# A change to a kernel

A Trainium2 kernel in raw Bass. Each change is traced through the code before it is run; then its result is given, and at the end why.

## The inputs

From the reference program:

~~~python
D_MODEL = 1024
BATCH = 1
SEQ = 256
DEPTH = 2
CTX_LEN = 256
GRID_W = 64
HEAD_DIM = 64
ROPE_THETA = 10000.0
EPS = 1e-6
NEG_INF = -1e30
D_FF = 2816
N_BRANCH = 4
BRANCH_W = 256
WA_Q_HEADS = 4
WA_KV_HEADS = 2
WA_WINDOW = 128
WA_BLOCK = 128
NA_HEADS = 4
NA_ROWS = 8
NA_COLS = 16
NA_QCOLS = 16
NA_KCOLS = 32
GA_Q_HEADS = 4
GA_KV_HEADS = 2
GA_BLOCK = 128
SSM_HEADS = 4
SSM_HEAD_DIM = 64
SSM_GROUPS = 2
SSM_STATE = 128
SSM_CONV = 5
SSM_CHUNK = 128
SSM_INNER = SSM_HEADS * SSM_HEAD_DIM
SSM_CONV_CH = SSM_INNER + 2 * SSM_GROUPS * SSM_STATE
IN_SIZES = (WA_Q_HEADS * HEAD_DIM, WA_KV_HEADS * HEAD_DIM, WA_KV_HEADS * HEAD_DIM,
            NA_HEADS * HEAD_DIM, NA_HEADS * HEAD_DIM, NA_HEADS * HEAD_DIM,
            GA_Q_HEADS * HEAD_DIM, GA_KV_HEADS * HEAD_DIM, GA_KV_HEADS * HEAD_DIM,
            SSM_INNER, SSM_CONV_CH, 2 * SSM_HEADS,
            N_BRANCH * D_MODEL)
kernel_name = 'hybrid_flow_backbone'
~~~

The reference program's inputs, by name, type and shape:

~~~text
x: float32 [1, 256, 1024]
c: float32 [1, 1024]
ctx: float32 [1, 256, 1024]
c_ctx: float32 [1024]
w_mod: float32 [2, 1024, 9216]
b_mod: float32 [2, 9216]
norm_ffn1: float32 [2, 1024]
ffn1_w_gate: float32 [2, 1024, 2816]
ffn1_w_up: float32 [2, 1024, 2816]
ffn1_w_down: float32 [2, 2816, 1024]
norm_mix: float32 [2, 1024]
w_in: float32 [2, 1024, 6920]
b_gate: float32 [2, 4096]
attn_sink: float32 [2, 4]
na_rpb: float32 [2, 4, 15, 31]
qk_norm_q: float32 [2, 64]
qk_norm_k: float32 [2, 64]
ssm_conv_w: float32 [2, 5, 768]
ssm_conv_b: float32 [2, 768]
ssm_dt_bias: float32 [2, 2, 4]
ssm_a_log: float32 [2, 2, 4]
ssm_d: float32 [2, 4]
ssm_norm: float32 [2, 256]
w_branch: float32 [2, 4, 256, 1024]
w_out: float32 [2, 1024, 1024]
norm_ffn2: float32 [2, 1024]
ffn2_w_gate: float32 [2, 1024, 2816]
ffn2_w_up: float32 [2, 1024, 2816]
ffn2_w_down: float32 [2, 2816, 1024]
final_norm: float32 [1024]
~~~

## The kernel

This version passes the check below. Parts that the changes do not touch are left out, as marked.

~~~python
from contextlib import ExitStack
import numpy as np
import concourse.bass as bass
from concourse import mybir
F32 = mybir.dt.float32
F32R = mybir.dt.float32r
ALU = mybir.AluOpType
ACT = mybir.ActivationFunctionType
AX_X = mybir.AxisListType.X
P = 128
LAYERS = 2
D = 1024
DC = D // P
LAT, CTX = 256, 256
TOK = LAT + CTX
FF = 2816
HD = 64
# ... lines 18 to 20 left out
SCALE = HD ** -0.5
# ... lines 22 to 26 left out
MOD_CHUNKS = 9 * DC
AQ, AK, AV, BQ, BK, BV, CQ, CK, CV, Z, XS, SB_, SC_ = 0, 2, 3, 4, 6, 8, 10, 12, 13, 14, 16, 18, 20
# ... lines 29 to 42 left out
V_BMOD, V_NORM, V_BGATE = 0, 72, 96
V_CONVW, V_CONVB, V_SNORM, V_QG, V_KG, V_FIN = 0, 30, 36, 38, 39, 40
PACK2 = 48
CONST_COLS = {}
# ... lines 47 to 57 left out
        lo, hi = CONST_COLS[name]
# ... lines 59 to 93 left out
class Signal:
# ... lines 95 to 97 left out
    def done(self, ins, step=None):
        ins.then_inc(self.sem, self.by)
        self.count += self.by
        self.values[self.name, step] = self.count
    def mark(self, step):
        self.values[self.name, step] = self.count
    def wait(self, eng, step):
        eng.wait_ge(self.sem, self.values.get((self.name, step), self.by))
class Unit:
    def __init__(self, kind, rows, dmas):
# ... lines 108 to 121 stand in the diff
    units, first = [], {}
    def stage(name, n, kind, rows, dmas=1):
        first[name] = len(units)
        units.extend(Unit(kind, rows, dmas) for _ in range(n))
    for l in range(LAYERS):
        if l == 0:
            stage("mod", MOD_FIRST, "mod", DC)
        for ffn in (1, 2):
            if ffn == 2:
                stage(("in", l), IN_CHUNKS, "product", DC)
                stage(("gates", l), EARLY, "product", DC)
                for d in range(DC):
# ... lines 134 to 147 stand in the diff
        count[unit.slot] += 16 * unit.dmas
        unit.loaded = count[unit.slot]
        unit.product = products
        products += unit.kind == "product"
    return units, first
def build(nc, values, x, c, ctx_tokens, c_ctx, w_mod, b_mod, norm_ffn1, ffn1_w_gate, ffn1_w_up, ffn1_w_down,
# ... lines 154 to 156 left out
    units, first = plan_units()
    product_units = [u for u, unit in enumerate(units) if unit.kind == "product"]
    ffn_weights = {1: (ffn1_w_gate, ffn1_w_up, ffn1_w_down), 2: (ffn2_w_gate, ffn2_w_up, ffn2_w_down)}
    with ExitStack() as ctx:
        def sb(name, shape, dt=F32, where=ctx):
            return where.enter_context(nc.sbuf_tensor(name, shape, dt))
        def signal(name, by=1):
            return Signal(nc, ctx, name, values, by)
        X = sb("X", [P, DC, TOK])
        h_hi = sb("h_hi", [P, DC, TOK], F32R)
        h_lo = sb("h_lo", [P, DC, TOK], F32R)
        raw = [sb(f"raw{s}", [P, SLOT_ROWS, P]) for s in range(SLOTS)]
        w_hi = [sb(f"w_hi{s}", [P, SLOT_ROWS, P], F32R) for s in range(2)]
        w_lo = [sb(f"w_lo{s}", [P, SLOT_ROWS, P], F32R) for s in range(2)]
# ... lines 171 to 177 left out
        mod = sb("mod", [P, MOD_CHUNKS, 2])
        gain = sb("gain", [P, 3, DC, 2])
        rstd = sb("rstd", [P, TOK])
        wa = sb("wa", [P, 2, TOK])
        wb = sb("wb", [P, 2, TOK])
# ... lines 183 to 191 left out
        gatev = sb("gatev", [P, 3, DC, 2])
# ... lines 193 to 206 left out
            inner_hi = sb("inner_hi", [P, 8, TOK], F32R, region)
            inner_lo = sb("inner_lo", [P, 8, TOK], F32R, region)
        with ExitStack() as region:
            Q = sb("Q", [P, 8, TOK], F32, region)
# ... lines 211 to 228 left out
        bank = [ctx.enter_context(nc.psum_tensor(f"bank{b}", [P, TOK], F32)) for b in range(8)]
        def const(name):
            lo, hi = CONST_COLS[name]
            return cst[:, lo:hi]
# ... lines 233 to 235 left out
        unit_done = ctx.enter_context(nc.semaphore("unit_done"))
        hi_made = ctx.enter_context(nc.semaphore("hi_made"))
        lo_made = ctx.enter_context(nc.semaphore("lo_made"))
        hi_used = ctx.enter_context(nc.semaphore("hi_used"))
# ... lines 240 to 243 left out
        added = ctx.enter_context(nc.semaphore("added"))
# ... lines 245 to 257 left out
        start_copied = signal("start_copied")
        cond_ready = signal("cond_ready")
# ... lines 260 to 265 stand in the diff
        h_hi_made = signal("h_hi_made")
        h_made = signal("h_made")
# ... lines 268 to 356 left out
        def streams(n):
            return range(n // LAT)
        inner_first = {}
        n_inner = 0
        for l in range(LAYERS):
            for ffn in (1, 2):
                for part, (_, n) in enumerate(PARTS):
                    inner_first[l, ffn, part] = n_inner
                    n_inner += n
        add_first = {}
        n_add = 0
# ... lines 368 to 378 stand in the diff
            if name == "out":
                return (l, 2), tokens(l, "ffn2")
            if name == (2, 2):
# ... lines 382 to 387 stand in the diff
            if name == (1, 2) and d == TURN_AT:
                return [(l, "rest")]
            return [(l + 1, "in")] if name == (2, 2) and d == TURN_AT and l + 1 < LAYERS else []
        @block.sync
        def _(sp):
            def columns(w, l, col, rows=None, row0=0):
                v = w[l].rearrange("(c p) n -> p c n", p=P)
                if rows is not None:
                    v = v[:, row0:row0 + rows, :]
                return v[:, :, bass.ds(col, P)]
            def load(u, i, per, *sources):
                unit = units[u]
                if u >= SLOTS or not isinstance(i, int):
                    old = units[u - SLOTS + per[0]]
                    if old.kind == "mod":
                        sp.wait_ge(unit_done, u - SLOTS + 1 + i * per[0])
                    else:
                        sp.wait_ge(lo_made, old.product - per[1] + 1 + i * per[1])
                for rows, src in sources:
                    sp.dma_start(raw[unit.slot][:, rows[0]:rows[1], :], src).then_inc(loaded[unit.slot], 16)
            def stage(u0, n, source):
                for j in range(SLOTS):
                    load(u0 + j, 0, (0, 0), *source(j))
                turns = (n - SLOTS) // SLOTS
                if turns > 0:
                    with sp.Fori(1, turns + 1) as i:
                        for j in range(SLOTS):
                            load(u0 + j, i, (SLOTS, SLOTS), *source(i * SLOTS + j))
                for j in range(SLOTS * (turns + 1), n):
                    load(u0 + j, 0, (0, 0), *source(j))
            cond_loads.done(sp.dma_start(cond_in[0:DC, :], c.rearrange("a (r c) -> (a r) c", c=P)))
            cond_loads.done(sp.dma_start(cond_in[DC:2 * DC, :], c_ctx.rearrange("(r c) -> r c", c=P)), "all")
            for l in range(LAYERS):
                if l == 0:
                    stage(first["mod"], MOD_FIRST, lambda j: [((0, DC), columns(w_mod, 0, j * P))])
                for ffn in (1, 2):
                    wg, wu, wd = ffn_weights[ffn]
                    if ffn == 2:
# ... lines 426 to 431 left out
                        for d in range(DC):
                            if d + AHEAD < DC:
# ... lines 434 to 440 stand in the diff
                        ahead = extra[2] if extra else 0
                        step = 1 + ahead
                        def turn_loads(i, per):
                            for j in range(4):
                                for q in range(ahead):
                                    load(u0 + step * j + q, i, per, ((0, DC), columns(
                                        w_mod, extra[0], i * (4 * ahead * P) + (extra[1] + ahead * j + q) * P)))
                                load(u0 + step * j + step - 1, i, per,
                                     ((0, DC), columns((wg, wu)[j % 2], l, i * (2 * P) + (c0 + j // 2) * P)))
# ... lines 450 to 456 stand in the diff
            out_stored.wait(sp, 1)
        def split_hi(act, n, i=0, per=(0, 0)):
# ... lines 459 to 462 left out
            if n >= 2:
                act.wait_ge(hi_used, n - 1 + i * per[1])
                act.wait_ge(lo_made, n - 1 + i * per[1])
            act.activation(w_hi[n % 2][:, 0:unit.rows, :], raw[unit.slot][:, 0:unit.rows, :], ACT.Copy).then_inc(hi_made, 1)
        def split_lo(dve, n, i=0, per=(0, 0)):
# ... lines 468 to 471 left out
            if n >= 2:
                dve.wait_ge(unit_done, product_units[n - 2] + 1 + i * per[0])
            dve.tensor_tensor(w_lo[n % 2][:, 0:unit.rows, :], raw[unit.slot][:, 0:unit.rows, :],
                              w_hi[n % 2][:, 0:unit.rows, :].bitcast(F32), ALU.subtract).then_inc(lo_made, 1)
# ... lines 476 to 482 left out
        def at(u0, j, i, step=1):
# ... lines 484 to 489 left out
        for key in sorted(MOD_AT):
# ... lines 491 to 496 left out
        def _(pe):
            def product(u, i, per, *terms):
                unit = units[u]
                s = unit.product % 2
                pe.wait_ge(hi_made, unit.product + 1 + i * per[1])
                for psum, row0, rows, rhs, before in terms:
                    for k in range(rows):
                        if before:
                            before(k)
                        hi, lo = rhs(k)
                        pe.matmul(psum, w_hi[s][:, row0 + k, :], hi, start=(k == 0), stop=False)
                        mm = pe.matmul(psum, w_hi[s][:, row0 + k, :], lo, start=False, stop=False)
                mm.then_inc(hi_used, 1)
                pe.wait_ge(lo_made, unit.product + 1 + i * per[1])
                for psum, row0, rows, rhs, _ in terms:
                    for k in range(rows):
                        mm = pe.matmul(psum, w_lo[s][:, row0 + k, :], rhs(k)[0], start=False, stop=(k == rows - 1))
                mm.then_inc(unit_done, 1)
# ... lines 515 to 529 left out
            def branch_product(l, d, n):
# ... lines 531 to 534 left out
                pe.wait_ge(lo_made, unit.product + 1)
                if d > 0 and d != 6:
                    merged.wait(pe, (l, d - 1 if d < 7 else 5))
                for k in range(4):
                    psum = branch_bank(d, k)[:, 0:n]
# ... lines 540 to 545 left out
                    if k == 3:
                        mm.then_inc(hi_used, 1)
# ... lines 548 to 550 left out
                        branch_done.done(mm, (l, d, k))
                mm.then_inc(unit_done, 1)
# ... lines 553 to 583 stand in the diff
                if j == 0 and m is not None:
                    pe.wait_ge(mod_copied, m)
                for k in range(DC):
                    rows = slice(32 * (k % 4), 32 * (k % 4) + 32)
                    mm = pe.matmul(bank[7][rows, j * P:(j + 1) * P], cact[:, k, :], raw[unit.slot][:, k, :],
                                   start=(k < 4), stop=(k >= 4))
                mm.then_inc(unit_done, 1)
            def turn_modulation(l, portion):
                mod_loads.wait(pe, (l, portion))
                r0, r1, _, _ = PORTIONS[l, portion]
# ... lines 594 to 600 left out
            def up(l, ffn, part, n):
# ... lines 602 to 607 left out
                def body(i):
                    start = 0
                    if part == 0 and isinstance(i, int) and i == 0:
# ... lines 611 to 613 left out
                        for j in range(2):
                            pe.wait_ge(silu_done if j == 0 else inner_made, c0)
# ... lines 616 to 618 left out
                    for j in range(start, 4):
# ... lines 620 to 623 left out
                        if not (isinstance(i, int) and i == 0):
                            read = silu_done if j % 2 == 0 else inner_made
                            pe.wait_ge(read, i * 2 + (c0 + j // 2 - 1))
                        product(*at(u0, j, i, step), (bank[j][:, 0:n], 0, DC, h_rhs(n), None))
                turns(pe, PARTS[part][1] // 2, body)
            def between(l, name, d):
# ... lines 630 to 645 stand in the diff
                if step == "qk":
                    n = in_tokens(l, NORMED[i])
                    if i > 0:
                        act_read.wait(pe, (l, "qk", i - 1))
                    squares.wait(pe, (l, "qk", i))
# ... lines 651 to 724 left out
            for l in range(LAYERS):
                last_layer = l == LAYERS - 1
                if l == 0:
                    cond_ready.wait(pe, "c")
                    cleared.wait(pe, "all")
                    for i in range(MOD_FIRST // 4):
# ... lines 731 to 734 left out
                        for k in start_chunks(i):
                            if k == 0:
                                pack_loads.wait(pe, "all")
                            if k >= 3:
                                start_copied.wait(pe, ("x", k - 3))
# ... lines 740 to 746 stand in the diff
                    down(l, 1, part, TOK)
                u0 = first["in", l]
                for pos, c in enumerate(IN_ORDER):
                    if pos >= 4:
                        projected.wait(pe, (l, IN_ORDER[pos - 4]))
                    if pos == 0:
                        const_loads.wait(pe, "all")
                        pe.wait_ge(inner_made, inner_first[l, 1, 2] + PARTS[2][1])
# ... lines 755 to 819 left out
                for t in range(mixer_turns(last_layer)):
# ... lines 821 to 824 left out
                    for j, idx in enumerate(gates_at(last_layer, t)):
# ... lines 826 to 828 left out
                        if j == 0:
# ... lines 830 to 837 left out
                            if t == last_source + 4:
                                for g in range(2):
                                    squares.wait(pe, (l, "ssm", g))
# ... lines 841 to 843 left out
                for d in range(DC):
# ... lines 845 to 848 left out
                        lo_pass(first["gate", l, j], bank[6][:, 0:n], n)
                    if d == 6:
# ... lines 851 to 861 stand in the diff
                for part in range(len(PARTS)):
                    up(l, 2, part, n)
                    down(l, 2, part, n)
            for t in range(2):
                for half in range(2):
                    for k in range(4 * half, 4 * half + 4):
                        if t == 0:
                            normed.wait(pe, ("final", k))
                        mm = pe.transpose(bank[2 * t + half][:, (k % 4) * P:(k % 4 + 1) * P], X[:, k, t * P:(t + 1) * P], const("ident"))
# ... lines 871 to 893 stand in the diff
                step = step_of(l, ffn, part)
                def body(i):
                    straight = isinstance(i, int)
                    for j in range(4):
                        _, ii, per = at(u0, j, i, step)
# ... lines 899 to 903 left out
                        if j % 2 == 0:
                            act.wait_ge(unit_done, u0 + step * (j + 1) + i * (4 * step))
                            if not (straight and c + 2 * i < 2):
                                act.wait_ge(inner_made, i * 2 + (c - 1))
                            act.activation(wa[:, (j // 2) % 2, 0:n], bank[j][:, 0:n], ACT.Silu).then_inc(silu_done, 1)
# ... lines 909 to 913 left out
            def copy_modulation(done, m):
                act.wait_ge(unit_done, done)
                if not (isinstance(m, int) and m == 0):
                    act.wait_ge(mod_stored, m * 32)
# ... lines 918 to 930 stand in the diff
                    n = in_tokens(l, c)
                    projected.wait(act, (l, c))
# ... lines 933 to 982 left out
            for l in range(LAYERS):
                last_layer = l == LAYERS - 1
                if l == 0:
                    for i in range(MOD_FIRST // 4):
# ... lines 987 to 995 left out
                                                             ACT.Copy), "packs")
                        for k in start_chunks(i):
# ... lines 998 to 1012 stand in the diff
                for pos, c in enumerate(IN_ORDER):
                    n = in_tokens(l, c)
                    split_hi(act, units[u0 + pos].product + 2)
                    act.wait_ge(unit_done, u0 + pos + 1)
                    src = bank[pos % 4][:, 0:n]
                    if XS <= c < XS + 6:
# ... lines 1019 to 1023 left out
                        ins = act.activation(padded[i % 2][:, 0:n // LAT, 2:2 + LAT], src.rearrange("p (s t) -> p s t", t=LAT), ACT.Copy)
                    else:
                        ins = act.activation(chunk(c)[:, 0:n], src, ACT.Silu if c in (Z, Z + 1) else ACT.Copy)
# ... lines 1027 to 1128 left out
                def split_merged(k):
                    merged.wait(act, (l, k))
                    if k == 0:
                        act.wait_ge(unit_done, first["gate", l, DC - 1] + 1)
                    h_hi_made.done(act.activation(h_hi[:, k, 0:n], Q[:, k, 0:n], ACT.Copy), (l, "merged", k))
                for d in range(DC):
# ... lines 1135 to 1138 left out
                    split_hi(act, units[first["branch", l, d]].product + 2)
                for k in range(DC):
# ... lines 1141 to 1151 stand in the diff
                    ins = act.activation(out_rows[:, t, half * 512:(half + 1) * 512], bank[2 * t + half][:, :], ACT.Copy)
                    start_copied.done(ins, ("out", t))
        @block.vector
        def _(dve):
            def link(ins):
                dve_link(dve, ins)
# ... lines 1158 to 1197 stand in the diff
                step = step_of(l, ffn, part)
                def body(i):
                    straight = isinstance(i, int)
                    for j in range(4):
                        _, ii, per = at(u0, j, i, step)
# ... lines 1203 to 1205 left out
                        if j % 2 == 1:
                            dve.wait_ge(unit_done, u0 + step * (j + 1) + i * (4 * step))
# ... lines 1208 to 1210 left out
                            dve.tensor_tensor(wb[:, b, 0:n], bank[j][:, 0:n], wa[:, b, 0:n], ALU.mult).then_inc(inner_made, 1)
                        if j % 2 == 1:
                            dve.wait_ge(inner_hi_made, i * 2 + (c + 1))
                            at_chunk = bass.ds(i * 2 + j // 2, 1)
                            dve.tensor_tensor(inner_lo[:, at_chunk, 0:n], wb[:, b:b + 1, 0:n],
# ... lines 1216 to 1239 stand in the diff
                                           vec1[:, l, V_BMOD + r0:V_BMOD + r1], ALU.add))
                for i in norms:
# ... lines 1242 to 1247 left out
                vectors.wait(dve, (l, portion))
            def prepare(l, step, i):
# ... lines 1250 to 1302 left out
                elif step == "cumtok":
                    link(dve.tensor_scalar(nct[:, :, :], bank[4][:, 0:32].rearrange("p (t r) -> p t r", t=4), -1.0, None, ALU.mult))
                    for j in range(2):
                        ins = dve.tensor_tensor(tct[:, j, :], tot[:, :], nct[:, 2 + j, :], ALU.add)
                    prepared.done(ins, (l, "cumtok", 0))
            start_loads.wait(dve, "all")
            for l in range(LAYERS):
                for g in range(2):
                    for half in range(2):
                        rows = slice(half * HD, (half + 1) * HD)
                        head = 4 * l + 2 * g + half
                        ins = dve.tensor_copy(skip_w[rows, l, g:g + 1], skip_all[rows, head:head + 1])
            link(ins)
            for l in range(LAYERS):
                last_layer = l == LAYERS - 1
# ... lines 1318 to 1333 stand in the diff
                for i in range(2):
                    ins = dve.memset(padded[i][:, :, 0:2], 0.0)
                    ins = dve.memset(padded[i][:, :, 2 + LAT:4 + LAT], 0.0)
# ... lines 1337 to 1440 left out
                for d in range(DC):
# ... lines 1442 to 1445 left out
                    for k in range(4):
# ... lines 1447 to 1449 left out
                        else:
                            dve.wait_ge(unit_done, first["branch", l, d] + 1)
# ... lines 1452 to 1454 left out
                    for k in range(1, 4):
                        merging.wait(dve, (l, d, k))
                        ins = dve.tensor_tensor(Q[:, d, 0:nq], Q[:, d, 0:nq], (gate_slot(d, k) if k < 3 else last_gate(d))[:, 0:nq], ALU.add)
                        if k < 3:
                            link(ins)
                    merged.done(ins, (l, d))
                    split_lo(dve, units[first["branch", l, d]].product + 2)
                for k in range(DC):
# ... lines 1463 to 1474 stand in the diff
        @block.gpsimd
        def _(pool):
# ... lines 1477 to 1484 left out
            def load_modulation(l, portion):
                pool.wait_ge(mod_stored, 32 * portion_fours[l, portion])
                r0, r1, _, _ = PORTIONS[l, portion]
                if portion != "in":
                    mod_turned.wait(pool, (l, "gate" if (l, portion) == (0, "rest") else "in"))
# ... lines 1490 to 1520 left out
            def mixer_transfers(l):
# ... lines 1522 to 1540 left out
                for d in range(DC):
# ... lines 1542 to 1544 left out
                        turned.wait(pool, (l, len(tasks) - 1, 1))
                    else:
# ... lines 1547 to 1552 stand in the diff
            load_modulation(0, "in")
            for l in range(LAYERS):
# ... lines 1555 to 1558 left out
            for key in sorted(MOD_AT):
                l, chunk0, ahead = MOD_AT[key]
                if key == (0, 1, 1):
# ... lines 1562 to 1578 stand in the diff
        'ffn2_w_up', 'ffn2_w_down', 'final_norm']
_OUTS = [((1, LAT, D), 'float32')]
# ... lines 1581 to 1588 left out
    for _ in range(2):
# ... lines 1590 to 1596 left out
~~~

## The check

Each version is built for the chip and then run in the instruction-level simulator with its race detector on. The run must end, and the outputs must be finite and agree with the reference within bounds. A version can fail by a data race, a semaphore race, a deadlock, NaN or inf, wrong values, a read of memory that it has not written, or a refusal by the build. The simulator fills memory that was never written with NaN and refuses most reads of bytes that still belong to an earlier tile.

## Change 1, to the kernel above

~~~diff
--- before.py
+++ after.py
@@ -108,14 +108,19 @@
         self.kind, self.rows, self.dmas = kind, rows, dmas
 SLOTS = 4
 SLOT_ROWS = 8
-PARTS = [(0, 8), (8, 8), (16, 6)]
+PARTS = [(0, 8), (8, 6), (14, 8)]
 MOD_FIRST = 16
 AHEAD = 3
 STORED = 3 * DC
 EARLY = STORED + AHEAD
-MOD_AT = {(0, 1, 0): (0, 16, 1), (0, 1, 1): (0, 32, 1), (0, 1, 2): (0, 48, 2),
-          (0, 2, 0): (1, 0, 1), (0, 2, 1): (1, 16, 1), (0, 2, 2): (1, 32, 1),
-          (1, 1, 0): (1, 44, 1), (1, 1, 2): (1, 60, 1)}
+MOD_AT = {(0, 1, 0): (0, 16, 1), (0, 1, 1): (0, 32, 2), (0, 1, 2): (0, 56, 1),
+          (0, 2, 0): (1, 0, 1), (0, 2, 1): (1, 16, 1), (0, 2, 2): (1, 28, 1),
+          (1, 1, 0): (1, 44, 1), (1, 1, 1): (1, 60, 1)}
+HALVED = [(0, (1, 2)), (0, "out"), (0, (2, 2)), (1, (1, 2))]
+def sweep_halves(l, name):
+    return 2 if (l, name) in HALVED else 1
+def sweep_steps(l, name):
+    return DC * sweep_halves(l, name)
 PORTIONS = {(0, "in"): (0, 2 * DC, (0,), ()), (0, "gate"): (2 * DC, 3 * DC, (), (0,)), (0, "rest"): (3 * DC, 9 * DC, (1, 2), (1, 2)),
             (1, "in"): (0, 3 * DC, (0,), (0,)), (1, "rest"): (3 * DC, 9 * DC, (1, 2), (1, 2))}
 def plan_units():
@@ -134,14 +139,14 @@
                     if d + AHEAD < DC:
                         stage(("gate", l, d + AHEAD), 1, "product", DC)
                     stage(("branch", l, d), 1, "product", DC)
-                stage(("out", l), DC, "product", DC)
+                stage(("out", l), sweep_steps(l, "out"), "product", DC)
             for part, (_, n) in enumerate(PARTS):
                 first["up", l, ffn, part] = len(units)
                 for _ in range(2 * n):
                     if (l, ffn, part) in MOD_AT:
                         units.extend(Unit("mod", DC, 1) for _ in range(MOD_AT[l, ffn, part][2]))
                     units.append(Unit("product", DC, 1))
-                stage(("down", l, ffn, part), DC, "product", n)
+                stage(("down", l, ffn, part), sweep_steps(l, (ffn, part)), "product", n)
     count, products = [0] * SLOTS, 0
     for u, unit in enumerate(units):
         unit.slot = u % SLOTS
@@ -260,6 +265,7 @@
         vectors = signal("vectors")
         squares = signal("squares")
         summed = signal("summed")
+        pooled = signal("pooled")
         sums = signal("sums")
         roots = signal("roots")
         normed = signal("normed")
@@ -368,11 +374,11 @@
         for l in range(LAYERS):
             for step in [(1, 0), (1, 1), (1, 2), "out", (2, 0), (2, 1), (2, 2)]:
                 add_first[l, step] = n_add
-                n_add += DC
+                n_add += sweep_steps(l, step)
         COND_AT = 256 + 2 * PACK2
         def start_chunks(i):
             return range(2 * i, 2 * i + 2)
-        TURN_AT = 5
+        TURN_AT = 6
         def next_norm(l, name):
             if name == (1, 2):
                 return (l, "mix"), TOK
@@ -382,6 +388,12 @@
                 return ((l + 1, 1), TOK) if l + 1 < LAYERS else (("final", 0), LAT)
             return None, 0
         n_roots = {next_norm(l, name)[0]: 3 * l + i for l in range(LAYERS) for i, name in enumerate([(1, 2), "out", (2, 2)])}
+        def sum_bank(key, st):
+            return bank[4 if key == (0, 1) and st == 1 else 6]
+        def norm_vectors(key):
+            return {1: 0, "mix": 1, 2: 2}[key[1]]
+        def stream_cols(st):
+            return slice(st * LAT, (st + 1) * LAT)
         def next_modulation(l, name, d):
             if (l, name, d) == (0, (1, 0), 0):
                 return [(0, "gate")]
@@ -434,7 +446,8 @@
                                 gate_load(first["gate", l, d + AHEAD], 3, d + AHEAD)
                             load(first["branch", l, d], 0, (0, 0),
                                  ((0, DC), w_branch[l].rearrange("k (c p) n -> p (k c) n", p=P)[:, :, d * P:(d + 1) * P]))
-                        stage(first["out", l], DC, lambda j: [((0, DC), columns(w_out, l, j * P))])
+                        for again in range(sweep_halves(l, "out")):
+                            stage(first["out", l] + again * DC, DC, lambda j: [((0, DC), columns(w_out, l, j * P))])
                     for part, (c0, n) in enumerate(PARTS):
                         u0 = first["up", l, ffn, part]
                         extra = MOD_AT.get((l, ffn, part))
@@ -450,7 +463,8 @@
                         turn_loads(0, (0, 0))
                         with sp.Fori(1, n // 2) as i:
                             turn_loads(i, (4 * step, 4))
-                        stage(first["down", l, ffn, part], DC, lambda j: [((0, n), columns(wd, l, j * P, n, c0))])
+                        for again in range(sweep_halves(l, (ffn, part))):
+                            stage(first["down", l, ffn, part] + again * DC, DC, lambda j: [((0, n), columns(wd, l, j * P, n, c0))])
             for t in range(2):
                 start_copied.wait(sp, ("out", t))
                 out_stored.done(sp.dma_start(out[0, t * P:(t + 1) * P, :], out_rows[:, t, :]), t)
@@ -553,31 +567,37 @@
             def first_pair(a, b, n, key, between=None):
                 for u, i, per in (a, b):
                     pe.wait_ge(lo_made, units[u].product + 1 + i * per[1])
-                for step in range(DC + 2):
-                    for which, ((u, _, _), k) in enumerate(((a, step), (b, step - 2))):
-                        if not 0 <= k < DC:
-                            continue
-                        if which == 0:
-                            h_made.wait(pe, (*key, k))
-                        s = units[u].product % 2
-                        psum, hi, lo = bank[which][:, 0:n], h_hi[:, k, 0:n], h_lo[:, k, 0:n]
-                        pe.matmul(psum, w_hi[s][:, k, :], hi, start=(k == 0), stop=False)
-                        mm = pe.matmul(psum, w_hi[s][:, k, :], lo, start=False, stop=False)
-                        if k == DC - 1:
-                            mm.then_inc(hi_used, 1)
-                        mm = pe.matmul(psum, w_lo[s][:, k, :], hi, start=False, stop=(k == DC - 1))
-                        if k == DC - 1:
-                            mm.then_inc(unit_done, 1)
-                            if which == 0 and between:
-                                between()
+                for st in streams(n):
+                    cols = stream_cols(st)
+                    last = st == streams(n)[-1]
+                    for step in range(DC + 2):
+                        if (st, step) == (0, 4) and key != (0, 1) and n > LAT:
+                            sum_squares(key, 1)
+                        for which, ((u, _, _), k) in enumerate(((a, step), (b, step - 2))):
+                            if not 0 <= k < DC:
+                                continue
+                            if which == 0:
+                                h_made.wait(pe, (*key, k, st))
+                            s = units[u].product % 2
+                            psum, hi, lo = bank[which][:, cols], h_hi[:, k, cols], h_lo[:, k, cols]
+                            pe.matmul(psum, w_hi[s][:, k, :], hi, start=(k == 0), stop=False)
+                            mm = pe.matmul(psum, w_hi[s][:, k, :], lo, start=False, stop=False)
+                            if k == DC - 1 and last:
+                                mm.then_inc(hi_used, 1)
+                            mm = pe.matmul(psum, w_lo[s][:, k, :], hi, start=False, stop=(k == DC - 1))
+                            if k == DC - 1 and last:
+                                mm.then_inc(unit_done, 1)
+                                if which == 0 and between:
+                                    between()
             def h_rhs(n):
                 return lambda k: (h_hi[:, k, 0:n], h_lo[:, k, 0:n])
-            def sum_squares(key, n):
-                summed.wait(pe, (key, DC - 2))
-                pe.matmul(bank[6][:, 0:n], const("ones"), wb[:, 1, 0:n], start=True, stop=False)
-                squares.wait(pe, (key, DC - 1))
-                mm = pe.matmul(bank[6][:, 0:n], const("ones"), wa[:, (DC - 1) % 2, 0:n], start=False, stop=True)
-                sums.done(mm, key)
+            def sum_squares(key, st):
+                cols = stream_cols(st)
+                (summed if key == (0, 1) else pooled).wait(pe, (key, DC - 2, st))
+                pe.matmul(sum_bank(key, st)[:, cols], const("ones"), wb[:, 1, cols], start=True, stop=False)
+                squares.wait(pe, (key, DC - 1, st))
+                mm = pe.matmul(sum_bank(key, st)[:, cols], const("ones"), wa[:, (DC - 1) % 2, cols], start=False, stop=True)
+                sums.done(mm, (key, st))
             def modulation(u, i, per, j, m):
                 unit = units[u]
                 pe.wait_ge(loaded[unit.slot], unit.loaded + i * (16 * per[0] // SLOTS))
@@ -630,16 +650,19 @@
                 key, n = next_norm(l, name)
                 for args in next_modulation(l, name, d):
                     turn_modulation(*args)
-                if key and d == DC - 1:
-                    sum_squares(key, n)
+                if key and (l, name) in HALVED and d == DC:
+                    sum_squares(key, 0)
+                if key and (l, name) not in HALVED and d == DC - 1:
+                    sum_squares(key, 0)
             def down(l, ffn, part, n):
                 u0, a0 = first["down", l, ffn, part], add_first[l, (ffn, part)]
                 rows = PARTS[part][1]
                 last = inner_first[l, ffn, part] + rows
-                for d in range(DC):
+                for d in range(sweep_steps(l, (ffn, part))):
                     if a0 + d >= 2:
                         pe.wait_ge(added, a0 + d - 1)
-                    product(u0 + d, 0, (0, 0), (bank[4 + d % 2][:, 0:n], 0, rows, lambda k: (inner_hi[:, k, 0:n], inner_lo[:, k, 0:n]),
+                    cols = stream_cols(d // DC) if (l, (ffn, part)) in HALVED else slice(0, n)
+                    product(u0 + d, 0, (0, 0), (bank[4 + d % 2][:, cols], 0, rows, lambda k: (inner_hi[:, k, cols], inner_lo[:, k, cols]),
                                                 (lambda k: pe.wait_ge(inner_lo_made, last - rows + k + 1)) if d == 0 else None))
                     between(l, (ffn, part), d)
             def prepare(l, step, i):
@@ -740,7 +763,8 @@
                             for t in range(4):
                                 mm = pe.transpose(bank[1 + k % 3][:, t * P:(t + 1) * P], x_in[:, t, k * P:(k + 1) * P], const("ident"))
                             pe_start.done(mm, ("x", k))
-                    sum_squares((0, 1), TOK)
+                    for st in range(2):
+                        sum_squares((0, 1), st)
                     turn_modulation(0, "in")
                 for part in range(len(PARTS)):
                     up(l, 1, part, TOK)
@@ -851,11 +875,12 @@
                         gate_open.wait(pe, (l, STORED + DC - 1))
                     branch_product(l, d, n)
                 u0, a0 = first["out", l], add_first[l, "out"]
-                for d in range(DC):
+                for d in range(sweep_steps(l, "out")):
                     pe.wait_ge(added, a0 + d - 1)
+                    cols = stream_cols(d // DC) if (l, "out") in HALVED else slice(0, n)
                     if d == 0:
                         merged.wait(pe, (l, 6))
-                    product(u0 + d, 0, (0, 0), (bank[4 + d % 2][:, 0:n], 0, DC, h_rhs(n),
+                    product(u0 + d, 0, (0, 0), (bank[4 + d % 2][:, cols], 0, DC, lambda k: (h_hi[:, k, cols], h_lo[:, k, cols]),
                                                 (lambda k: h_made.wait(pe, (l, "merged", k))) if d == 0 else None))
                     between(l, "out", d)
                 n = tokens(l, "ffn2")
@@ -871,23 +896,31 @@
                     pe_start.done(mm, ("out", t, half))
         @block.scalar
         def _(act):
-            def square(key, n, k):
+            def square(key, k, st):
                 if k >= 2:
-                    summed.wait(act, (key, max(k - 2, 1)))
-                squares.done(act.activation(wa[:, k % 2, 0:n], X[:, k, 0:n], ACT.Square), (key, k))
+                    pooled.wait(act, (key, max(k - 2, 1), st))
+                squares.done(act.activation(wa[:, k % 2, stream_cols(st)], X[:, k, stream_cols(st)], ACT.Square), (key, k, st))
+            def square_start(k):
+                if k >= 2:
+                    summed.wait(act, ((0, 1), max(k - 2, 1), 1))
+                squares.done(act.activation(wa[:, k % 2, :], X[:, k, :], ACT.Square), ((0, 1), k, 0))
+                squares.mark(((0, 1), k, 1))
             def root(key, psum_signal, step, psum, dst, scale):
                 psum_signal.wait(act, step)
                 roots.done(act.activation(dst, psum, ACT.Sqrt, bias=eps_col[0:psum.shape[0], 0:1], scale=scale), key)
-            def norm_block(l, which, n, mod_i):
-                root((l, which), sums, (l, which), bank[6][:, 0:n], rstd[:, 0:n], 1.0 / D)
-                vectors.wait(act, (l, "in" if mod_i == 0 else "rest"))
-                for k in range(DC):
-                    normed.wait(act, (l, which, k))
-                    for st in streams(n):
-                        cols = slice(st * LAT, (st + 1) * LAT)
-                        ins = act.activation(h_hi[:, k, cols], wa[:, k % 2, cols], ACT.Identity,
-                                             bias=mod[:, 3 * mod_i * DC + k, st:st + 1])
-                    h_hi_made.done(ins, (l, which, k))
+            def norm_root(key, st):
+                root((key, st), sums, (key, st), sum_bank(key, st)[:, stream_cols(st)], rstd[:, stream_cols(st)], 1.0 / D)
+                if key[0] != "final":
+                    vectors.wait(act, (key[0], "in" if key[1] == 1 else "rest"))
+            def norm_hi(key, k, st):
+                normed.wait(act, (*key, k, st))
+                h_hi_made.done(act.activation(h_hi[:, k, stream_cols(st)], wa[:, k % 2, stream_cols(st)], ACT.Identity,
+                                              bias=mod[:, 3 * norm_vectors(key) * DC + k, st:st + 1]), (*key, k, st))
+            def norm_block(key, halves):
+                for st in halves:
+                    norm_root(key, st)
+                    for k in range(DC):
+                        norm_hi(key, k, st)
             def up(l, ffn, part, n):
                 u0, c0 = first["up", l, ffn, part], inner_first[l, ffn, part]
                 n0 = units[u0].product
@@ -918,13 +951,18 @@
                 act.activation(mod_row[:, :], bank[7][:, :], ACT.Copy).then_inc(mod_copied, 1)
             def block_splits(l, name, u0):
                 key, n = next_norm(l, name)
-                for d in range(DC):
+                halved = (l, name) in HALVED
+                for d in range(sweep_steps(l, name)):
                     if key and d == 0:
                         act.activation(early_root[:, n_roots[key]:n_roots[key] + 1], eps_col[:, 0:1], ACT.Sqrt)
                     split_hi(act, units[u0].product + d + 2)
                     if key:
                         act.wait_ge(added, add_first[l, name] + d + 1)
-                        square(key, n, d)
+                        square(key, d % DC, d // DC)
+                        if halved and d == DC:
+                            norm_root(key, 0)
+                        if halved and d >= DC:
+                            norm_hi(key, d - DC, 0)
             def prepare(l, step, i):
                 if step == "square":
                     c = NORMED[i]
@@ -998,15 +1036,15 @@
                             pe_start.wait(act, ("x", k))
                             start_copied.done(act.activation(X[:, k, :], bank[1 + k % 3][:, :], ACT.Copy), ("x", k))
                             start_copied.wait(act, ("x", k))
-                            square((0, 1), TOK, k)
+                            square_start(k)
                     const_loads.done(act.dma_start(cst[:, FIRST_CONSTS:CONSTS], consts[:, FIRST_CONSTS:CONSTS]), "all")
                     for s in range(2):
                         split_hi(act, s)
-                norm_block(l, 1, TOK, 0)
+                norm_block((l, 1), range(2) if l == 0 else range(1, 2))
                 for part in range(len(PARTS)):
                     up(l, 1, part, TOK)
                     block_splits(l, (1, part), first["down", l, 1, part])
-                norm_block(l, "mix", TOK, 1)
+                norm_block((l, "mix"), range(1, 2))
                 layer_loads.wait(act, l)
                 act_prepared.done(act.activation(wdt_hi[:, :, :], wdt_raw[:, :, :], ACT.Copy), (l, "wdt_hi"))
                 u0 = first["in", l]
@@ -1141,11 +1179,11 @@
                     split_merged(k)
                 block_splits(l, "out", first["out", l])
                 n = tokens(l, "ffn2")
-                norm_block(l, 2, n, 2)
+                norm_block((l, 2), range(1) if last_layer else range(1, 2))
                 for part in range(len(PARTS)):
                     up(l, 2, part, n)
                     block_splits(l, (2, part), first["down", l, 2, part])
-            root("final", sums, ("final", 0), bank[6][:, 0:LAT], rstd[:, 0:LAT], 1.0 / D)
+            norm_root(("final", 0), 0)
             for t in range(2):
                 for half in range(2):
                     pe_start.wait(act, ("out", t, half))
@@ -1158,40 +1196,37 @@
             def split_h(key, n, source, k):
                 h_hi_made.wait(dve, (*key, k))
                 h_made.done(dve.tensor_tensor(h_lo[:, k, 0:n], source, h_hi[:, k, 0:n].bitcast(F32), ALU.subtract), (*key, k))
-            def add_square(key, n, k):
-                squares.wait(dve, (key, k))
+            def add_square_start(k):
+                squares.wait(dve, ((0, 1), k, 1))
                 if k == 1:
-                    summed.done(dve.tensor_tensor(wb[:, 1, 0:n], wa[:, 0, 0:n], wa[:, 1, 0:n], ALU.add), (key, k))
+                    summed.done(dve.tensor_tensor(wb[:, 1, :], wa[:, 0, :], wa[:, 1, :], ALU.add), ((0, 1), k, 0))
                 elif k > 1:
-                    summed.wait(dve, (key, k - 1))
-                    summed.done(dve.tensor_tensor(wb[:, 1, 0:n], wb[:, 1, 0:n], wa[:, k % 2, 0:n], ALU.add), (key, k))
-            def invert_root(key, n):
-                roots.wait(dve, key)
-                link(dve.reciprocal(rstd[:, 0:n], rstd[:, 0:n]))
-            def norm_block(l, which, n, mod_i):
-                key = (l, which)
-                if key != (0, 1):
-                    invert_root(key, n)
-                for k in range(DC + 1):
-                    if k < DC:
-                        if k >= 2:
-                            h_hi_made.wait(dve, (l, which, k - 2))
-                            h_made.wait(dve, (l, which, k - 2))
-                        for st in streams(n):
-                            cols = slice(st * LAT, (st + 1) * LAT)
-                            ins = dve.scalar_tensor_tensor(out=wa[:, k % 2, cols], in0=X[:, k, cols], scalar=gain[:, mod_i, k, st:st + 1],
-                                                           in1=rstd[:, cols], op0=ALU.mult, op1=ALU.mult)
-                        normed.done(ins, (l, which, k))
-                    if k >= 1:
-                        j = k - 1
-                        normed.wait(dve, (l, which, j))
-                        h_hi_made.wait(dve, (l, which, j))
-                        for st in streams(n):
-                            cols = slice(st * LAT, (st + 1) * LAT)
-                            ins = dve.scalar_tensor_tensor(out=h_lo[:, j, cols], in0=wa[:, j % 2, cols],
-                                                           scalar=mod[:, 3 * mod_i * DC + j, st:st + 1],
-                                                           in1=h_hi[:, j, cols].bitcast(F32), op0=ALU.add, op1=ALU.subtract)
-                        h_made.done(ins, (l, which, j))
+                    summed.wait(dve, ((0, 1), k - 1, 1))
+                    summed.done(dve.tensor_tensor(wb[:, 1, :], wb[:, 1, :], wa[:, k % 2, :], ALU.add), ((0, 1), k, 0))
+                summed.mark(((0, 1), k, 1))
+            def norm_invert(key, st):
+                roots.wait(dve, (key, st))
+                link(dve.reciprocal(rstd[:, stream_cols(st)], rstd[:, stream_cols(st)]))
+            def norm_scale(key, k, st):
+                if k >= 2:
+                    h_hi_made.wait(dve, (*key, k - 2, st))
+                    h_made.wait(dve, (*key, k - 2, st))
+                normed.done(dve.scalar_tensor_tensor(out=wa[:, k % 2, stream_cols(st)], in0=X[:, k, stream_cols(st)], scalar=gain[:, norm_vectors(key), k, st:st + 1],
+                                                     in1=rstd[:, stream_cols(st)], op0=ALU.mult, op1=ALU.mult), (*key, k, st))
+            def norm_lo(key, k, st):
+                normed.wait(dve, (*key, k, st))
+                h_hi_made.wait(dve, (*key, k, st))
+                h_made.done(dve.scalar_tensor_tensor(out=h_lo[:, k, stream_cols(st)], in0=wa[:, k % 2, stream_cols(st)],
+                                                     scalar=mod[:, 3 * norm_vectors(key) * DC + k, st:st + 1],
+                                                     in1=h_hi[:, k, stream_cols(st)].bitcast(F32), op0=ALU.add, op1=ALU.subtract), (*key, k, st))
+            def norm_block(key, halves):
+                for st in halves:
+                    norm_invert(key, st)
+                    for k in range(DC + 1):
+                        if k < DC:
+                            norm_scale(key, k, st)
+                        if k >= 1:
+                            norm_lo(key, k - 1, st)
             def up(l, ffn, part, n):
                 u0, c0 = first["up", l, ffn, part], inner_first[l, ffn, part]
                 n0 = units[u0].product
@@ -1216,24 +1251,31 @@
                                               inner_hi[:, at_chunk, 0:n].bitcast(F32), ALU.subtract).then_inc(inner_lo_made, 1)
                 turns(dve, PARTS[part][1] // 2, body)
             def add_block(l, name, u0, n, gate_i):
-                norm_key, norm_n = next_norm(l, name)
-                for d in range(DC):
+                key, _ = next_norm(l, name)
+                halved = (l, name) in HALVED
+                for d in range(sweep_steps(l, name)):
                     split_lo(dve, units[u0 + d].product + 2)
-                    if norm_key and d > 0:
-                        add_square(norm_key, norm_n, d - 1)
                     for args in next_modulation(l, name, d):
                         modulation_vectors(*args)
                     dve.wait_ge(unit_done, u0 + d + 1)
-                    for st in streams(n):
-                        cols = slice(st * LAT, (st + 1) * LAT)
-                        ins = dve.scalar_tensor_tensor(out=X[:, d, cols], in0=bank[4 + d % 2][:, cols], scalar=gatev[:, gate_i, d, st:st + 1],
-                                                       in1=X[:, d, cols], op0=ALU.mult, op1=ALU.add)
+                    for st in [d // DC] if halved else streams(n):
+                        ins = dve.scalar_tensor_tensor(out=X[:, d % DC, stream_cols(st)], in0=bank[4 + d % 2][:, stream_cols(st)],
+                                                       scalar=gatev[:, gate_i, d % DC, st:st + 1],
+                                                       in1=X[:, d % DC, stream_cols(st)], op0=ALU.mult, op1=ALU.add)
                     ins.then_inc(added, 1)
+                    if halved and d == DC:
+                        norm_invert(key, 0)
+                    if halved and d >= DC:
+                        norm_scale(key, d - DC, 0)
+                        if d > DC:
+                            norm_lo(key, d - DC - 1, 0)
+                if halved:
+                    norm_lo(key, DC - 1, 0)
             def modulation_vectors(l, portion):
                 mod_turned.wait(dve, (l, portion))
                 start_copied.wait(dve, "packs")
                 if (l, portion) == (1, "in"):
-                    dve.wait_ge(added, add_first[l - 1, (1, 2)] + DC)
+                    dve.wait_ge(added, add_first[l - 1, (1, 2)] + sweep_steps(l - 1, (1, 2)))
                 r0, r1, norms, gates = PORTIONS[l, portion]
                 for s in range(2):
                     link(dve.tensor_tensor(mod[:, r0:r1, s], bank[7][:, s * MOD_CHUNKS + r0:s * MOD_CHUNKS + r1],
@@ -1318,16 +1360,15 @@
                 nq = tokens(l, "q")
                 if l == 0:
                     for k in range(DC - 1):
-                        add_square((0, 1), TOK, k)
+                        add_square_start(k)
                     for s in range(2):
                         split_lo(dve, s)
-                    invert_root((0, 1), TOK)
                     modulation_vectors(0, "in")
-                norm_block(l, 1, TOK, 0)
+                norm_block((l, 1), range(2) if l == 0 else range(1, 2))
                 for part in range(len(PARTS)):
                     up(l, 1, part, TOK)
                     add_block(l, (1, part), first["down", l, 1, part], TOK, 0)
-                norm_block(l, "mix", TOK, 1)
+                norm_block((l, "mix"), range(1, 2))
                 act_prepared.wait(dve, (l, "wdt_hi"))
                 prepared.done(dve.tensor_tensor(wdt_lo[:, :, :], wdt_raw[:, :, :], wdt_hi[:, :, :].bitcast(F32), ALU.subtract), (l, "wdt"))
                 u0 = first["in", l]
@@ -1463,12 +1504,11 @@
                     split_h((l, "merged"), nq, Q[:, k, 0:nq], k)
                 add_block(l, "out", first["out", l], nq, 1)
                 n = tokens(l, "ffn2")
-                norm_block(l, 2, n, 2)
+                norm_block((l, 2), range(1) if last_layer else range(1, 2))
                 for part in range(len(PARTS)):
                     up(l, 2, part, n)
                     add_block(l, (2, part), first["down", l, 2, part], n, 2)
-            roots.wait(dve, "final")
-            link(dve.reciprocal(rstd[:, 0:LAT], rstd[:, 0:LAT]))
+            norm_invert(("final", 0), 0)
             for k in range(DC):
                 normed.done(dve.scalar_tensor_tensor(out=X[:, k, 0:LAT], in0=X[:, k, 0:LAT], scalar=vec2[:, 0, V_FIN + k:V_FIN + k + 1],
                                                      in1=rstd[:, 0:LAT], op0=ALU.mult, op1=ALU.mult), ("final", k))
@@ -1547,6 +1587,16 @@
                         merged.wait(pool, (l, d - 2))
                     for k in range(3):
                         gates_loaded[d % 2].done(pool.dma_start(gate_slot(d, k)[:, 0:n], gate_rows[l, k * DC + d, :, 0:n]), (l, d))
+            def add_squares(l, name):
+                key, n = next_norm(l, name)
+                for st in streams(n):
+                    squares.wait(pool, (key, 0, st))
+                    for k in range(1, DC - 1):
+                        squares.wait(pool, (key, k, st))
+                        if k > 1:
+                            pooled.wait(pool, (key, k - 1, st))
+                        before = wa[:, 0, stream_cols(st)] if k == 1 else wb[:, 1, stream_cols(st)]
+                        pooled.done(pool.tensor_tensor(wb[:, 1, stream_cols(st)], before, wa[:, k % 2, stream_cols(st)], ALU.add), (key, k, st))
             small_loads(0)
             with pool.Fori(0, MOD_FIRST // 4) as i:
                 store_modulation(0, i * 4, i)
@@ -1562,17 +1612,23 @@
                     load_modulation(0, "gate")
                 if key == (0, 2, 0):
                     load_modulation(0, "rest")
+                    add_squares(0, (1, 2))
                     neighbourhood_bias(0)
                     mixer_transfers(0)
+                    add_squares(0, "out")
                 if key == (1, 1, 0):
                     load_modulation(1, "in")
+                    add_squares(0, (2, 2))
                     small_loads(1)
                 m0 = mod_first[key]
                 with pool.Fori(0, PARTS[key[2]][1] // 2 * ahead) as i:
                     store_modulation(l, i * 4 + chunk0, i + m0)
             load_modulation(1, "rest")
+            add_squares(1, (1, 2))
             neighbourhood_bias(1)
             mixer_transfers(1)
+            add_squares(1, "out")
+            add_squares(1, (2, 2))
 _INS = ['x', 'c', 'ctx', 'c_ctx', 'w_mod', 'b_mod', 'norm_ffn1', 'ffn1_w_gate', 'ffn1_w_up', 'ffn1_w_down',
         'norm_mix', 'w_in', 'b_gate', 'attn_sink', 'na_rpb', 'qk_norm_q', 'qk_norm_k', 'ssm_conv_w', 'ssm_conv_b',
         'ssm_dt_bias', 'ssm_a_log', 'ssm_d', 'ssm_norm', 'w_branch', 'w_out', 'norm_ffn2', 'ffn2_w_gate',
~~~

### Trace

1. The diff, hunk by hunk.
 - Constants: `PARTS` becomes 8, 6, 8; `MOD_AT` is re-dealt; `HALVED`, `sweep_halves`, `sweep_steps` are new.
 - `plan_units`: "out" and "down" stages get 16 units when halved.
 - Semaphore `pooled`; `add_first`; `TURN_AT` 6; helpers `sum_bank`, `norm_vectors`, `stream_cols`.
 - SP: weights of halved sweeps are loaded twice.
 - PE: `first_pair` runs per stream (banks 0, 1); `sum_squares` per stream (bank 6, bank 4 at start); `down` and "out" per stream (banks 4, 5).
 - ACT: squares, roots and `norm_hi` per stream, stream 0 inside the sweep.
 - DVE: `norm_scale` and `norm_lo` per stream, stream 0 inside the sweep.
 - Pool: `add_squares` on `wb[:, 1]`, `wa`.

2. Modulation counts. Layer 0: 16 at the start; (0,1,0) gives 8·2·1, chunks 16–31; (0,1,1) gives 6·2·2=24, 32–55; (0,1,2) gives 16, 56–71. Layer 1: 0–15, then 12 (16–27), 16 (28–43), 16 (44–59), 12 (60–71). All 72 are covered. Pool trips are `PARTS[key[2]][1] // 2 * ahead`: 6 trips of four for (0,1,1), which is 24. The inner buffers hold 8 chunks, and no part exceeds 8.

3. Loads. A halved sweep calls `stage(first + again*DC, DC, ...)`. For 8 units: four straight, one `Fori(1, 2)` trip with per (4,4). The second call starts at u0+8 and waits for `units[u-4]`, the fifth to eighth units of the first call. Sixteen units match `sweep_steps`. Up turns with ahead=2 carry 12 units, a multiple of SLOTS, so slots repeat.

4. Counts on `added`. `add_first` grows by 16 for halved sweeps and DVE increments once per step. PE waits for `a0 + d - 1` before writing bank 4+d%2: at d=8 that is add 6, the former reader of bank 4. The (1,"in") wait is raised to `sweep_steps`. Closed.

5. Does the halved sweep deadlock at d=8? PE runs product 8, then `sum_squares(key, 0)`, needing `pooled` (6,0) and `squares` (7,0). ACT issues the latter after `added` of d=7. DVE adds d=8, then waits in `norm_invert` for `roots`. ACT at d=8 does split_hi(+10), waits added, squares (0,1), and then `norm_root`, which waits `sums`. PE has issued that right after product 8. DVE's split at d=9 needs hi of +11, which ACT makes at d=9 after `norm_hi(key,0,0)`, which needs only `norm_scale` at DVE d=8. At d=10 `norm_scale` k=2 waits h_made of k=0, made at d=9. At the end d=15 gives scale 7 and lo 6, and `norm_lo(key, DC - 1, 0)` follows the loop. No cycle.

6. Is `h_hi` overwritten while "out" still reads it? In the (0,"out") sweep the products read `h_hi[:, k, cols]` with `cols = stream_cols(d // DC)`: columns 0–255 for d<8, 256–511 for d≥8. `norm_hi(key, d - DC, 0)` writes 0–255 and follows `normed`, which DVE issues after `unit_done` of d=8. All stream 0 reads are complete; the remaining reads use other columns. Stream 1 is normalised only after `sums` (key,1), which PE issues after the whole sweep. `h_lo` has the same ordering.

7. `wa` and `wb`. During d≥8, squares write `wa[:, k%2, 256:512]` while `norm_scale` writes 0:256. The latter comes after `sums` (key,0), so the pool's reads and PE's reads of stream 0 squares are over. ACT square k waits `pooled` max(k-2,1): k=2 and k=3 wait for the add that read both slots, k=4 for add 2, k=7 for add 5. Pool adds k=1..6, each from k=2 after `pooled` k-1. Its first `wb[:, 1]` write follows `squares` (1,st), which follows `added`, behind the up phase's DVE and ACT uses. Later up writes of `wb` follow `unit_done` of the first pair, after PE's stream 1 sum. SBUF float32 add is legal on GpSimd, and no PSUM is touched.

8. Bank 6 and the written bits. The stream 1 sum writes `bank[6][:, 256:512]` at `(st, step) == (0, 4)`. ACT read bank 6 stream 0 in `norm_root(key, 0)`; could the two meet? PE already waited `h_made` (key,0,0), which descends from that root. The Trainium skill's PSUM page says a start clears the bits of the whole bank, not the data; the stream 0 sum was finished and read. In `first_pair`, bank 0 stream 1 starts after step 9 of stream 0, when both groups are closed. For (0,1) the two sums follow each other with ACT possibly reading bank 6, so stream 1 goes to bank 4. Its later writer, the down sweep, is behind `h_made`.

9. Does the stream 1 sum always run when awaited? ACT and DVE call `norm_block(..., range(1, 2))` for (0,"mix"), (0,2), (1,1), (1,"mix"). PE issues it only if `n > LAT`. For up in layer 0 and the first up of layer 1 n is TOK. For (1,"mix"), n at the first "in" pair stands on a line that is left out; a LAT there would hang. The printed lines do not decide it, and the verdict does not rest on it. In the last layer's ffn2 n is LAT, `norm_block((l, 2), range(1))` uses stream 0 only, and its sum is issued at d=7.

10. Signals. `unit_done` and `hi_used` fire only when `last`, so two per pair as before; `between()` still runs after unit a and before b. `sum_squares` increments only `sums`. New keys such as (key, st) are produced by `norm_root` before use; `summed.mark` and `squares.mark` give the start's stream 1 keys the current count, which covers the full-width instruction. `pooled` has one producer.

11. Modulation vectors. `TURN_AT` 6 puts (l,"rest") and (l+1,"in") before d=8, where stream 0's norm reads gain and mod. DVE waits `vectors` itself and ACT waits in `norm_root`. Pool issues `load_modulation` before `add_squares` in each case, so PE's turn at d=6 is fed: load(0,"rest"), load(1,"in") and load(1,"rest") all precede their sweep's adds. The (1,"rest") stores now end with part (1,1,1), ahead of the sweep of part 2. `small_loads(1)` moves behind the adds of (0,(2,2)); the printed consumer `layer_loads.wait(act, l)` comes after layer 1's first ffn.

12. DVE read-after-write. `norm_scale` of stream 0 reads X written at d=0..7; `norm_invert` waits `roots`, which descends from `added` for all eight. `rstd` goes through `link`, and `norm_lo` waits `normed`. For the last sweep, DVE's `norm_invert(("final", 0), 0)` matches `norm_root(("final", 0), 0)`, and the ("final", k) keys for PE stay.

13. Weighing. No fault follows from the printed lines. The riskiest new access is `norm_hi` writing `h_hi` during the second half of the "out" sweep, closed by `cols = stream_cols(d // DC)` together with DVE's `unit_done` wait. Residual doubt lies in the unseen first "in" pair and in unseen waits that might assume eight steps. The forecast is a pass.

Verdict before the run: it passes the check (chance of passing: 85 in 100).

### Result

The version passed the check. It also gave the right result on a Trainium2 chip.

## Why change 1 passed

A near version failed with a data race:

~~~text
PsumBankConflict: PSUM bank conflict (core 0): Activation READ(bank6) and the earlier PE WRITE(bank6) both use PSUM bank 6, partitions 0-31, and nothing orders them: the earlier instruction is PE instruction #169 and engine Activation is only synchronized with PE instructions through #167.
Prior Instruction I-1876 :  PE Matmult wait:S[squares]>=8 out=[dt.float32@bank6_set+256:[[512, 128], [1, 256]]] in=[dt.float32@wa_set+768:[[1024, 128], [1, 256]], dt.float32@cst_set+128:[[3712, 128], [1, 128]]] start_tensor_calc=False stop_tensor_calc=True tile_size=(128, 128) tile_position=(0, 0)  update:S[sums]++1
[cut]
~~~

From that version to this one:

~~~diff
--- before.py
+++ after.py
@@ -389,4 +389,6 @@
             return None, 0
         n_roots = {next_norm(l, name)[0]: 3 * l + i for l in range(LAYERS) for i, name in enumerate([(1, 2), "out", (2, 2)])}
+        def sum_bank(key, st):
+            return bank[4 if key == (0, 1) and st == 1 else 6]
         def norm_vectors(key):
             return {1: 0, "mix": 1, 2: 2}[key[1]]
@@ -593,7 +595,7 @@
                 cols = stream_cols(st)
                 (summed if key == (0, 1) else pooled).wait(pe, (key, DC - 2, st))
-                pe.matmul(bank[6][:, cols], const("ones"), wb[:, 1, cols], start=True, stop=False)
+                pe.matmul(sum_bank(key, st)[:, cols], const("ones"), wb[:, 1, cols], start=True, stop=False)
                 squares.wait(pe, (key, DC - 1, st))
-                mm = pe.matmul(bank[6][:, cols], const("ones"), wa[:, (DC - 1) % 2, cols], start=False, stop=True)
+                mm = pe.matmul(sum_bank(key, st)[:, cols], const("ones"), wa[:, (DC - 1) % 2, cols], start=False, stop=True)
                 sums.done(mm, (key, st))
             def modulation(u, i, per, j, m):
@@ -908,5 +910,5 @@
                 roots.done(act.activation(dst, psum, ACT.Sqrt, bias=eps_col[0:psum.shape[0], 0:1], scale=scale), key)
             def norm_root(key, st):
-                root((key, st), sums, (key, st), bank[6][:, stream_cols(st)], rstd[:, stream_cols(st)], 1.0 / D)
+                root((key, st), sums, (key, st), sum_bank(key, st)[:, stream_cols(st)], rstd[:, stream_cols(st)], 1.0 / D)
                 if key[0] != "final":
                     vectors.wait(act, (key[0], "in" if key[1] == 1 else "rest"))
~~~

At the start PE issues both sums back to back, `for st in range(2): sum_squares((0, 1), st)`, while ACT reads the stream 0 sum in `norm_root` as soon as `sums` reports it. Nothing makes PE wait for that read. `sum_bank` puts stream 1 of key (0, 1) in bank 4, so the read of bank 6 and the next matmuls use different banks.

The near version kept both in bank 6. Its message names PE #169, a write at `bank6_set+256` with `squares>=8` and an increment of `sums`: the closing matmul of stream 1. ACT was synchronised only through #167, likely the closing matmul of stream 0. The columns are disjoint, but the skill page on PSUM states that two engines in one bank and quadrant at once collide, disjoint columns included.

Other keys can stay in bank 6. Their stream 1 sum is issued at `(st, step) == (0, 4)`, after PE has waited for `h_made` of stream 0, which descends from ACT's root. The other new overlap, `norm_hi` writing `h_hi` in a halved sweep, is kept apart by `cols = stream_cols(d // DC)` and DVE's wait on `unit_done`.

The trace in hindsight. Step 8 decided it: it gives the bank 4 choice and the `h_made` order that protects bank 6 elsewhere; the near version's message confirms the first. Step 9 has a false phrase: "a LAT there would hang". `Signal.wait` uses `self.values.get((self.name, step), self.by)`, so a `sums` key never recorded waits for 1, already met by then; ACT would read bank 6 without its sum. Step 9 left n at the first "in" pair of layer 1 open because the line that gives it is left out; the pass settles that for this version. Step 12 relies on `link`, whose body `dve_link` is left out, and step 7's claim about the up phase's uses is partly on left-out lines. The other counts hold on recount.

To carry over. When one PSUM reduction is split into parts that run back to back, check whether another engine may still read the first part's bank while TensorE writes the next; disjoint columns do not separate them, so a different bank or quadrant, or something that orders the read and the write (such as a wait on the reader, or a reader that waits for the last part), is needed.
